# Transformer block with mLSTM and pooling mixer and routed experts

A Trainium2 kernel in Tile, and a series of changes to it. Each change is traced through the code, then its result is given.

The first stage walks the 2048 tokens in four chunks of 512, runs the mLSTM and pooling mixer, writes the residual to `acc`, and routes each token into per-expert lists in `table`. The second stage loops over 32 experts: weights are loaded and split into high and low F32R parts, rows of `h2d` are gathered in blocks of 128, `core` runs the gate, up and down matmuls in PSUM, and a scatter with addition returns the result to `acc`. Block 0 of each expert always runs, blocks 1 and 2 run inside `tc.If`, and a dynamic loop handles any further blocks. Within `core(e, 0, x0, after)` the calls to `after` prepare the weights and transposed rows of the next expert. Semaphores and slot reuse are generated from each tile's recorded readers and writers.

## The kernel

This version passes the check below. Parts that the changes do not touch are left out, as marked.

~~~python
from contextlib import ExitStack
import concourse.bass as bass
import concourse.tile as tile
from concourse import mybir
from concourse.bass import ds
from concourse._compat import with_exitstack
F32 = mybir.dt.float32
F32R = mybir.dt.float32r
BF16 = mybir.dt.bfloat16
I32 = mybir.dt.int32
AF = mybir.ActivationFunctionType
OP = mybir.AluOpType
AX = mybir.AxisListType
PSUM = bass.MemoryType.PSUM
DRAM = bass.MemoryType.DRAM
P = 128
T = 2048
D = 1024
DM = 512
NH = 4
DH = 128
EPS = 1e-6
NE = 32
NGR = 4
EPG = 8
DE = 512
KT = D // P
CH = 512
NT = CH // P
NC = T // CH
CAP = T
BIG = 3.0e38
COL_U, COL_V, COL_O, COL_I, COL_P = 0, 512, 1024, 1536, 1544
WINDOWS = (2, 4, 8, 16)
HALO = 15
NB = 3
def bc(ap, shape):
    return ap.to_broadcast(shape)
def row_ap(ap, n, parts=P):
    return bass.AP(tensor=ap.tensor, offset=ap.offset, ap=[[0, parts], [1, n]])
@with_exitstack
def body(ctx, tc, x, c, ada_w, ada_b, norm1_g, w_in, conv_w, conv_b, w_q, w_k, b_igate, b_fgate,
# ... lines 43 to 45 left out
    V, S, G, PE, SP = nc.vector, nc.scalar, nc.gpsimd, nc.tensor, nc.sync
    x2 = x.rearrange("b s d -> (b s) d")
    o2 = out.rearrange("b s d -> (b s) d")
    dram = ctx.enter_context(tc.tile_pool(name="dram", bufs=1, space=DRAM))
    acc = dram.tile([T, D], F32, name="acc")
    h2d = dram.tile([T, D], F32, name="h2d")
    table = dram.tile([NE * CAP, 2], F32, name="table")
    const = ctx.enter_context(tc.tile_pool(name="const", bufs=1))
    ident = const.tile([P, P], F32, name="ident")
    V.memset(ident, 1.0)
    G.affine_select(ident, ident, pattern=[[-1, P]], compare_op=OP.is_equal, fill=0.0, base=0, channel_multiplier=1)
    gfd = dram.tile([1, D], F32, name="gfd")
    mad = dram.tile([NC, 2, NH, 2, NT // 2, P], F32, name="mad")
    base_e = const.tile([P, NE], F32, name="base_e")
    G.iota(base_e, pattern=[[CAP, NE]], base=0, channel_multiplier=0, allow_small_or_imprecise_dtypes=True)
    carry = const.tile([P, NE], F32, name="carry")
    V.tensor_copy(carry, base_e)
    cnt_i = const.tile([P, NE], I32, name="cnt_i")
    def rsqrt(pool, v, shape, name):
        y = pool.tile(shape, F32, name=name)
        t = pool.tile(shape, F32, name=name + "_t")
        V.tensor_scalar(y.bitcast(I32), v.bitcast(I32), -0.5, 1597463007.0, op0=OP.mult, op1=OP.add)
        for _ in range(3):
            V.scalar_tensor_tensor(t, v, -0.5, y, op0=OP.mult, op1=OP.mult)
            V.tensor_tensor(t, t, y, op=OP.mult)
            V.scalar_tensor_tensor(y, t, 1.5, y, op0=OP.add, op1=OP.mult)
        return y
    def split(hi, lo, src, lo_eng=None):
        S.activation(hi, src, AF.Copy)
        (lo_eng or V).tensor_tensor(lo, src, hi.bitcast(F32), op=OP.subtract)
    with ExitStack() as actx:
        ca = actx.enter_context(tc.tile_pool(name="ca", bufs=1))
        wk = actx.enter_context(tc.tile_pool(name="wk", bufs=2))
        small = actx.enter_context(tc.tile_pool(name="small", bufs=2))
        ps = actx.enter_context(tc.tile_pool(name="ps", bufs=4, space=PSUM))
        def big(shape):
            return ps.tile(shape, F32, name="big", tag="big", bufs=4)
        def sm(shape):
            return ps.tile(shape, F32, name="sm", tag="sm", bufs=4)
        cc = ca.tile([P, KT], F32, name="cc")
        SP.dma_start(cc, c.rearrange("b (p j) -> p (b j)", p=P))
        n1 = ca.tile([P, KT], F32, name="n1")
        SP.dma_start(n1, norm1_g[0].rearrange("(p j) -> p j", p=P))
        ab = ca.tile([P, 2, KT], F32, name="ab")
        SP.dma_start(ab, bass.AP(tensor=ada_b.tensor, offset=ada_b.offset, ap=[[KT, P], [D, 2], [1, KT]]))
        silc = ca.tile([P, KT], F32, name="silc")
        S.activation(silc, cc, AF.Silu)
        ones = ca.tile([P, P], F32, name="ones")
        V.memset(ones, 1.0)
        A1 = ca.tile([P, KT], F32, name="A1")
        B1 = ca.tile([P, KT], F32, name="B1")
        A2 = ca.tile([P, D], F32, name="A2")
        B2 = ca.tile([P, D], F32, name="B2")
        gate_a = ca.tile([P, D], F32, name="gate_a")
        aw = ada_w[0].rearrange("(p j) n -> p j n", j=KT)
        def ada_sum(six, a):
            for j in range(KT):
                w = wk.tile([P, D], F32, name="adaw", tag="h2", bufs=2)
                SP.dma_start(w, aw[:, j, six * D:(six + 1) * D])
                s = silc[:, j:j + 1]
                if j == 0:
                    V.tensor_scalar(a, w, s, None, op0=OP.mult)
                else:
                    V.scalar_tensor_tensor(a, w, s, a, op0=OP.mult, op1=OP.add)
                yield
        def ada_col(six, dst, bias, g):
            a = wk.tile([P, D], F32, name="adaacc", tag="h2T", bufs=1)
            yield from ada_sum(six, a)
            pc = sm([P, KT])
            for j in range(KT):
                PE.matmul(pc[:, j:j + 1], a[:, j::KT], ones[:, 0:1], start=True, stop=True)
            V.tensor_tensor(dst, pc, bias, op=OP.add)
            if g is not None:
                V.scalar_tensor_tensor(dst, dst, 1.0, g, op0=OP.add, op1=OP.mult)
            yield
        def ada_row(six, dst, g):
            yield from ada_sum(six, dst)
            for hf in range(2):
                s = slice(hf * 512, hf * 512 + 512)
                b = wk.tile([P, 512], F32, name="adab", tag="xrh", bufs=2)
# ... lines 126 to 129 left out
                if g is not None:
                    gr = wk.tile([P, 512], F32, name="adag", tag="x1h", bufs=3)
# ... lines 132 to 134 left out
        def ada_rest():
            yield from ada_row(2, gate_a, None)
            yield from ada_row(4, A2, norm2_g[0])
            yield from ada_row(3, B2, None)
            gate_f = wk.tile([P, D], F32, name="gate_f", tag="h2T", bufs=1)
            yield from ada_row(5, gate_f, None)
            SP.dma_start(gfd, gate_f[0:1, :])
            yield
        xqs = {}
        def load_x(ch):
            if ch >= NC:
                return
            for t in range(NT):
                xq = wk.tile([P, D], F32, name="xq", bufs=NT)
                r = (ch * NT + t) * P
                SP.dma_start(xq, x2[r:r + P, :])
                xqs[ch, t] = xq
# ... lines 152 to 156 left out
        wq_s = ca.tile([P, NH, DH], F32, name="wq_s")
        wk_s = ca.tile([P, NH, DH], F32, name="wk_s")
        wp_s = ca.tile([P, NH, DH], F32, name="wp_s")
# ... lines 160 to 163 left out
        vrow = wk.tile([36, P], F32, name="vrow", tag="t2k", bufs=3)
# ... lines 165 to 169 left out
        vec = ca.tile([P, 9, 4], F32, name="vec")
        V.tensor_copy(vec.rearrange("p a b -> p (a b)"), vps)
        cw, cb, ng, sk, bp, pscl = vec[:, 0:4, :], vec[:, 4, :], vec[:, 5, :], vec[:, 6, :], vec[:, 7, :], vec[:, 8, :]
        bps = ca.tile([P, 4], F32, name="bps")
        V.tensor_tensor(bps, bp, pscl, op=OP.mult)
        bi = ca.tile([NH, 1], F32, name="bi")
        bf = ca.tile([NH, 1], F32, name="bf")
        S.dma_start(bi, b_igate.rearrange("l h -> h l"))
        S.dma_start(bf, b_fgate.rearrange("l h -> h l"))
        wif = ca.tile([P, KT, 8], F32, name="wif")
        wi = w_in[0].rearrange("(p j) n -> p j n", j=KT)
        S.dma_start(wif, wi[:, :, COL_I:COL_I + 8])
        wr = ca.tile([P, KT, 36], F32, name="wr")
        S.dma_start(wr[:, :, 0:4], w_rg[0].rearrange("(p j) n -> p j n", j=KT))
        S.dma_start(wr[:, :, 4:36], w_re[0].rearrange("(p j) n -> p j n", j=KT))
        br = ca.tile([P, 36], F32, name="br")
        S.dma_start(br[:, 0:4], row_ap(b_rg, 4))
        S.dma_start(br[:, 4:36], row_ap(b_re, 32))
        pen = ca.tile([P, P], F32, name="pen")
        V.memset(pen, 0.0)
        G.affine_select(pen, pen, pattern=[[1, P]], compare_op=OP.is_ge, fill=1.0e30, base=0, channel_multiplier=-1)
        upper = ca.tile([P, P], BF16, name="upper")
        V.memset(upper, 1.0)
        G.affine_select(upper, upper, pattern=[[1, P]], compare_op=OP.is_gt, fill=0.0, base=0, channel_multiplier=-1)
        onesb = ca.tile([P, P], BF16, name="onesb")
        V.memset(onesb, 1.0)
        one4 = ca.tile([NH, P], F32, name="one4")
        V.memset(one4, 1.0)
        i4m = ca.tile([P, NGR], F32, name="i4m")
        G.iota(i4m, pattern=[[1, NGR]], base=0, channel_multiplier=0, allow_small_or_imprecise_dtypes=True)
        i8m = ca.tile([P, EPG], F32, name="i8m")
        G.iota(i8m, pattern=[[1, EPG]], base=0, channel_multiplier=0, allow_small_or_imprecise_dtypes=True)
        iott = ca.tile([P, T // P], F32, name="iott")
        G.iota(iott, pattern=[[P, T // P]], base=0, channel_multiplier=1, allow_small_or_imprecise_dtypes=True)
        wcor = ca.tile([P, NGR, HALO + 1], F32, name="wcor")
# ... lines 205 to 208 left out
        fill = wk.tile([P, P, 2], F32, name="fill", tag="t2k", bufs=3)
# ... lines 210 to 214 left out
        u = ca.tile([P, NH, 3 + CH], F32, name="u")
        V.memset(u[:, :, 0:3], 0.0)
        uc = ca.tile([P, NH, CH], F32, name="uc")
        pt = ca.tile([P, NH, HALO + CH], F32, name="pt")
        V.memset(pt[:, :, 0:HALO], 0.0)
        so = u[:, :, 3:3 + CH]
        utail = ca.tile([P, NH, 3], F32, name="utail")
        ptail = ca.tile([P, NH, HALO], F32, name="ptail")
        v1 = ca.tile([P, NT, NH, DH + 1], F32, name="v1")
        V.memset(v1[:, :, :, DH:DH + 1], 1.0)
        C = ca.tile([P, NH, DH + 1], F32, name="C")
        V.memset(C, 0.0)
        mx = ca.tile([NH, 1 + CH // 2], F32, name="mx")
        V.memset(mx[:, 0:1], 0.0)
        hh = ca.tile([P, KT, CH], F32R, name="hh")
        hl = ca.tile([P, KT, CH], F32R, name="hl")
        HK = KT // 2
        def mm3(out_, ah, al, bh, bl, first, last):
            PE.matmul(out_, ah, bh, start=first, stop=False)
            PE.matmul(out_, ah, bl, start=False, stop=False)
            PE.matmul(out_, al, bh, start=False, stop=last)
        def unit_list(ch):
            for vh in range(2):
                for kh in range(2):
                    yield "v", vh, kh
            for kind in "upo":
                for g in range(2):
                    for kh in range(2):
                        yield kind, g, kh
            for hf in range(2):
                for kk in (2, 3, 0, 1):
                    yield "w", hf, kk
        cols_of = {"u": COL_U, "p": COL_P, "o": COL_O, "v": COL_V}
        raw_q, unit_q = [], []
        def fetch(spec):
            kind, g, kh = spec
            ks = slice(kh * HK, (kh + 1) * HK)
            if kind == "w":
                raw = wk.tile([P, 2, 512], F32, name="wraw", tag="wraw", bufs=2)
                SP.dma_start(raw, w_out[0, kh * 2 * P:(kh + 1) * 2 * P, g * 512:g * 512 + 512]
                             .rearrange("(i p) n -> p i n", p=P))
            else:
                w = 264 if (kind, g) == ("v", 0) else 256
                raw = wk.tile([P, HK, w], F32, name="wraw", tag="wraw", bufs=2)
                c0 = cols_of[kind] + g * 256
# ... lines 260 to 263 left out
        def prepare():
            raw = raw_q.pop(0)
            hi = wk.tile(list(raw.shape), F32R, name="whi", tag="whi", bufs=2)
            lo = wk.tile(list(raw.shape), F32R, name="wlo", tag="wlo", bufs=2)
            split(hi, lo, raw)
            unit_q.append((hi, lo))
        specs = [s_ for ch in range(NC) for s_ in unit_list(ch)]
        pos = [0, 0]
        def next_unit():
            while pos[0] < len(specs) and pos[0] < pos[1] + 3:
                fetch(specs[pos[0]])
                pos[0] += 1
            while raw_q and len(unit_q) < 2:
                prepare()
                if pos[0] < len(specs):
                    fetch(specs[pos[0]])
                    pos[0] += 1
            pos[1] += 1
            return unit_q.pop(0)
        STEP = 6
        class Counter:
            n = 0
        def tick(n=3):
            Counter.n += n
            if Counter.n >= STEP:
                Counter.n = 0
                return True
            return False
        def in_v(ch, vh, ifc):
            w = 264 if vh == 0 else 256
            pb = [big([P, w]) for _ in range(NT)]
            for kh in range(2):
                hi, lo = next_unit()
                for t in range(NT):
                    for k in range(HK):
                        kk = kh * HK + k
                        mm3(pb[t], hh[:, kk, t * P:(t + 1) * P], hl[:, kk, t * P:(t + 1) * P],
                            hi[:, k, :], lo[:, k, :], kk == 0, kk == KT - 1)
                        if tick(1.5):
                            yield
# ... lines 304 to 307 left out
        def in_w(evac):
            pb = [big([P, CH]) for _ in range(2)]
            for kh in range(2):
                hi, lo = next_unit()
                for b in range(2):
                    for k in range(HK):
                        kk = kh * HK + k
                        mm3(pb[b], hi[:, k, b * P:(b + 1) * P], lo[:, k, b * P:(b + 1) * P],
                            hh[:, kk, :], hl[:, kk, :], kk == 0, kk == KT - 1)
                        if tick():
# ... lines 318 to 320 left out
        def ev_u(b, p_):
            S.activation(u[:, b, 3:3 + CH], p_, AF.Copy)
        def ev_p(b, p_):
            S.activation(pt[:, b, HALO:HALO + CH], p_, AF.Copy)
        def ev_o(b, p_):
            S.activation(so[:, b, :], p_, AF.Tanh, scale=0.5)
            V.tensor_scalar(so[:, b, :], so[:, b, :], 0.5, 0.5, op0=OP.mult, op1=OP.add)
        def out_w(ch, hf, ss, need_y):
            cs = slice(hf * 512, hf * 512 + 512)
            pb = [big([P, 512]) for _ in range(NT)]
            xr = {}
            for n, kk in enumerate((2, 3, 0, 1)):
                if n == 2:
                    need_y()
                hi, lo = next_unit()
                for i in range(2):
                    k = kk * 2 + i
                    src = so[:, k, :] if k < 4 else pt[:, k - 4, HALO:HALO + CH]
                    yh = wk.tile([P, CH], F32R, name="yh", bufs=2)
                    yl = wk.tile([P, CH], F32R, name="yl", bufs=2)
                    split(yh, yl, src)
                    for t in range(NT):
                        mm3(pb[t], yh[:, t * P:(t + 1) * P], yl[:, t * P:(t + 1) * P], hi[:, i, :], lo[:, i, :],
                            n == 0 and i == 0, n == 3 and i == 1)
                        if tick():
                            yield
            for t in range(NT):
                r = (ch * NT + t) * P
                xr = wk.tile([P, 512], F32, name="xrh", bufs=2)
                SP.dma_start(xr, x2[r:r + P, cs])
                x1 = wk.tile([P, 512], F32, name="x1h", bufs=3)
                V.tensor_tensor(x1, pb[t], gate_a[:, cs], op=OP.mult)
                G.tensor_tensor(x1, x1, xr, op=OP.add)
                SP.dma_start(acc[r:r + P, cs], x1)
                junk = wk.tile([P, 512], BF16, name="junk2", bufs=1)
                S.activation(junk, x1, AF.Square, accum_out=ss[:, t, hf:hf + 1])
        def make_hT(ch):
            ss = small.tile([P, NT], F32, name="ss1")
            xs = [xqs[ch, t] for t in range(NT)]
            for t in range(NT):
                junk = wk.tile([P, D], BF16, name="junk", tag="t2k", bufs=3)
# ... lines 362 to 367 left out
            for j in range(KT):
# ... lines 369 to 371 left out
                hf = wk.tile([P, CH], F32, name="hf", tag="t2k", bufs=3)
                S.activation(hf, p_, AF.Identity, scale=A1[:, j:j + 1], bias=B1[:, j:j + 1])
                V.tensor_copy(hh[:, j, :], hf)
                V.tensor_tensor(hl[:, j, :], hf, hh[:, j, :].bitcast(F32), op=OP.subtract)
                yield
        RT = 2
        RW = RT * P
        def rows(ch, ifc, res):
            for t0 in range(0, NT, RT):
# ... lines 381 to 384 left out
                ir = small.tile([NH, RW], F32, name="ir", bufs=1)
                fr = small.tile([NH, RW], F32, name="fr", tag="fr", bufs=1)
                lf = small.tile([NH, RW], F32, name="lf", bufs=1)
                br_ = small.tile([NH, RT, P], F32, name="brow", bufs=1)
                ma = small.tile([NH, 2, RT, P], F32, name="ma", bufs=1)
# ... lines 390 to 408 left out
                ws = small.tile([NH, RT, P], F32, name="wsr", tag="fr", bufs=1)
# ... lines 410 to 421 left out
                cols = small.tile([P, RT, 3, NH], F32, name="cols", bufs=4)
# ... lines 423 to 425 left out
        def conv():
            for h in range(NH):
                V.tensor_scalar(uc[:, h, :], u[:, h, 0:CH], cw[:, 0, h:h + 1], None, op0=OP.mult)
                for j in range(1, 4):
                    V.scalar_tensor_tensor(uc[:, h, :], u[:, h, j:j + CH], cw[:, j, h:h + 1], uc[:, h, :],
                                           op0=OP.mult, op1=OP.add)
                yield
            V.tensor_copy(utail, u[:, :, CH:CH + 3])
            V.tensor_copy(u[:, :, 0:3], utail)
            for h in range(NH):
                S.activation(uc[:, h, :], uc[:, h, :], AF.Silu, bias=cb[:, h:h + 1])
            yield
        def mlstm(ch, res):
            late = None
            for t in range(NT):
                cols = res[t // RT][:, t % RT]
                tk = slice(t * P, (t + 1) * P)
                den = small.tile([P, NH], F32, name="den")
                ssq = small.tile([P, NH], F32, name="ssq")
                bcs = wk.tile([P, NH, 2, P], F32, name="bcs", bufs=2)
# ... lines 446 to 449 left out
                for hp in range(2):
# ... lines 451 to 455 left out
                    qk = wk.tile([P, 4, P], F32, name="qk", bufs=2)
                    S.activation(qk, pqk, AF.Copy)
                    qks.append(qk)
                    Dm = wk.tile([P, 2, P], F32, name="Dm", bufs=2)
# ... lines 460 to 469 left out
                for hp in range(2):
# ... lines 471 to 476 left out
                    qs = wk.tile([P, 2, P], F32, name="qs", bufs=2)
                    V.tensor_tensor(qs, qk[:, 0:2, :], bcs[:, 2 * hp:2 * hp + 2, 1, :], op=OP.mult)
                    V.tensor_tensor(Dm, Dm, psk[:, 0:2, :], op=OP.mult)
                    kw = wk.tile([P, 2, P], F32, name="kw", bufs=2)
# ... lines 481 to 485 left out
                for hp in range(2):
# ... lines 487 to 497 left out
                    nu = wk.tile([P, 2, DH + 1], F32, name="nu", bufs=2)
                    S.activation(nu, pn, AF.Copy)
                    nus.append(nu)
                    for i in range(2):
                        h = 2 * hp + i
                        jk = wk.tile([P, DH], BF16, name="jk", bufs=1)
# ... lines 504 to 509 left out
        def mlstm_end(t, cols, nus, den, ssq):
            tk = slice(t * P, (t + 1) * P)
            V.tensor_tensor(den, den, cols[:, 2, :], op=OP.max)
            V.reciprocal(den, den)
# ... lines 514 to 518 left out
            hn = wk.tile([P, NH, P], F32, name="hn", bufs=1)
# ... lines 520 to 525 left out
            zt = wk.tile([P, NH, P], F32, name="zt", tag="t2k", bufs=3)
# ... lines 527 to 531 left out
        def y_mul():
            for h in range(NH):
                (G if h % 2 else V).tensor_tensor(so[:, h, :], so[:, h, :], uc[:, h, :], op=OP.mult)
            yield
        def pool(ch):
            V.tensor_copy(ptail, pt[:, :, CH:CH + HALO])
            n = HALO + CH
            for g, w in enumerate(WINDOWS):
                s = wk.tile([P, HALO + CH], F32, name="pl0", tag="t2k2", bufs=2)
                V.tensor_tensor(s[:, 1:n], pt[:, g, 1:n], pt[:, g, 0:n - 1], op=OP.add)
                lo, step = 1, 2
                while step < w:
                    s2 = wk.tile([P, HALO + CH], F32, name="pl1", tag="t2k2", bufs=2)
                    V.tensor_tensor(s2[:, lo + step:n], s[:, lo + step:n], s[:, lo:n - step], op=OP.add)
                    lo, step, s = lo + step, step * 2, s2
                if ch == 0:
                    V.tensor_tensor(s[:, HALO:2 * HALO + 1], s[:, HALO:2 * HALO + 1], wcor[:, g, :], op=OP.mult)
                V.scalar_tensor_tensor(s[:, HALO:n], s[:, HALO:n], 1.0 / w, pt[:, g, HALO:n], op0=OP.mult,
                                       op1=OP.subtract)
                py = sm([P, CH])
                PE.matmul(py, wp_s[:, g, :], s[:, HALO:n], start=True, stop=True)
                S.activation(pt[:, g, HALO:n], py, AF.Identity, scale=pscl[:, g:g + 1], bias=bps[:, g:g + 1])
                yield
        def second(ch, ss2):
            ss = small.tile([P, NT], F32, name="ss2s")
# ... lines 557 to 560 left out
            lg = small.tile([P, NT, 36], F32, name="lg")
            for t in range(NT):
                r = (ch * NT + t) * P
                h2 = wk.tile([P, D], F32, name="h2", tag="h2", bufs=2)
# ... lines 565 to 568 left out
                h2T = wk.tile([P, KT, P], F32, name="h2T", bufs=1)
# ... lines 570 to 582 left out
        def first_max(vals, n, iota, name):
            m = small.tile([P, NT, 1], F32, name=name + "m", bufs=1)
            V.tensor_reduce(m, vals, axis=AX.X, op=OP.max)
            k = small.tile([P, NT, n], F32, name=name + "k", bufs=1)
            V.tensor_tensor(k, vals, bc(m, [P, NT, n]), op=OP.is_equal)
            V.scalar_tensor_tensor(k, k, -16.0, bc(iota[:, None, :], [P, NT, n]), op0=OP.mult, op1=OP.add)
            kmin = small.tile([P, NT, 1], F32, name=name + "n", bufs=1)
            V.tensor_reduce(kmin, k, axis=AX.X, op=OP.min)
            V.tensor_tensor(k, k, bc(kmin, [P, NT, n]), op=OP.is_equal)
            return k, m
        scats = []
        def route(ch, lg):
            ge = lg[:, :, 0:NGR]
            og, gm = first_max(ge, NGR, i4m, "g")
            eg = small.tile([P, NT, NGR], F32, name="eg", bufs=1)
            V.tensor_tensor(eg, ge, bc(gm, [P, NT, NGR]), op=OP.subtract)
            S.activation(eg, eg, AF.Exp)
            gg = small.tile([P, NT, 1], F32, name="gg", bufs=1)
# ... lines 601 to 604 left out
            se = small.tile([P, NT, NGR, EPG], F32, name="se", bufs=1)
            es = small.tile([P, NT, EPG], F32, name="es", bufs=1)
# ... lines 607 to 613 left out
            e2 = small.tile([P, NT, EPG], F32, name="e2", bufs=1)
# ... lines 615 to 617 left out
            pay = small.tile([P, NT, 2, 2], F32, name="pay")
            dl = small.tile([P, NT, 1], F32, name="dl", bufs=1)
            V.tensor_tensor(dl, m2, m1, op=OP.subtract)
            S.activation(dl, dl, AF.Exp)
            dn = small.tile([P, NT, 1], F32, name="dn", bufs=1)
# ... lines 623 to 630 left out
            oh = small.tile([P, 2, NT, NGR, EPG], F32, name="oh", bufs=1)
# ... lines 632 to 636 left out
            ob = small.tile([P, NT, NE], BF16, name="ob", bufs=1)
# ... lines 638 to 640 left out
            for t in range(NT + 1):
                for t2 in range(min(t + 1, NT)):
                    PE.matmul(pr[:, t, :], upper if t2 == t else onesb, ob[:, t2, :], start=(t2 == 0),
                              stop=(t2 == min(t, NT - 1)))
            rk = small.tile([P, NT, NE], F32, name="rk", bufs=1)
            V.tensor_tensor(rk, pr[:, 0:NT, :], bc(carry[:, None, :], [P, NT, NE]), op=OP.add)
            V.tensor_tensor(carry, pr[:, NT, :], carry, op=OP.add)
            sl = small.tile([P, 2, NT], F32, name="sl", bufs=1)
# ... lines 649 to 651 left out
            si = small.tile([P, 2, NT], I32, name="si")
# ... lines 653 to 663 left out
        def step():
            while side:
                try:
                    next(side[0])
                    return
                except StopIteration:
                    side.pop(0)
        def finish(*gens):
            while any(g in side for g in gens):
                step()
        def dense(gen, every=1):
            n = 0
            for _ in gen:
                n += 1
                if n % every == 0:
                    step()
# ... lines 680 to 682 left out
        for ch in range(NC):
            load_x(ch + 1)
            if ch == 0:
                side.append(ada_rest())
            else:
                side.append(second(ch - 1, ss2))
            ifc = small.tile([P, NT, 8], F32, name="ifc")
# ... lines 690 to 712 left out
            ss2 = small.tile([P, NT, 2], F32, name="ss2")
            def need_y():
                finish(ml)
                if not done:
                    for _ in y_mul():
                        pass
                    done.append(1)
            done = []
            nxt = None
            for hf in range(2):
                dense(out_w(ch, hf, ss2, need_y))
                if hf == 0 and ch + 1 < NC:
                    nxt = make_hT(ch + 1)
                    side.insert(0, nxt)
# ... lines 727 to 731 left out
    lst = const.tile([1, 2 * NE + 1], I32, name="llist")
    def late_blocks(lp):
        nb = lp.tile([1, NE], F32, name="lnb")
        inc = lp.tile([1, NE], F32, name="linc")
        one = lp.tile([1, NE], F32, name="lone")
        jj = lp.tile([1, NE], F32, name="ljj")
        le = lp.tile([1, NE, NE], F32, name="lle")
        ej = lp.tile([1, NE], F32, name="lej")
        bj = lp.tile([1, NE], F32, name="lbj")
        V.memset(nb, 0.0)
        V.memset(one, 1.0)
        for b in range(NB, CAP // P):
            V.scalar_tensor_tensor(nb, carry[0:1, :], float(b * P), nb, op0=OP.is_gt, op1=OP.add)
        V.tensor_tensor_scan(inc, one, nb, 0.0, op0=OP.mult, op1=OP.add)
# ... lines 746 to 751 left out
        V.tensor_tensor(bj, jj, bj, op=OP.subtract)
        V.tensor_scalar(bj, bj, float(NB), float(CAP // P - 1), op0=OP.add, op1=OP.min)
        V.tensor_copy(lst[:, 0:NE], ej)
        V.tensor_copy(lst[:, NE:2 * NE], bj)
        V.tensor_copy(lst[:, 2 * NE:2 * NE + 1], inc[:, NE - 1:NE])
    with ExitStack() as mctx:
        cm = mctx.enter_context(tc.tile_pool(name="cm", bufs=1))
        wb = mctx.enter_context(tc.tile_pool(name="wb", bufs=2))
        ps = mctx.enter_context(tc.tile_pool(name="psm", bufs=2, space=PSUM))
        cnt = [nc.values_load(cnt_i[0:1, e:e + 1], min_val=0, max_val=CAP) for e in range(NE)]
        tab = table.rearrange("(e b p) k -> b e (p k)", b=CAP // P, p=P)
        tb = cm.tile([NB * NE, 2 * P], F32, name="tb")
        for b in range(NB):
            SP.dma_start(tb[b * NE:(b + 1) * NE, :], tab[b])
        tp = ps.tile([P, 2, NB * NE], F32, name="pxt", tag="pxt", bufs=2)
        for i in range(2):
            PE.transpose(tp[:, i, :], tb[:, i::2], ident[:NB * NE, :NB * NE])
        gts = cm.tile([P, NB * NE], F32, name="gts")
        V.tensor_copy(gts, tp[:, 1, :])
        gix = cm.tile([P, NB * NE], I32, name="gix")
        six = cm.tile([P, NB * NE], I32, name="six")
        V.tensor_copy(six, tp[:, 0, :])
        lim = cm.tile([P, NB, NE], F32, name="lim")
        for b in range(NB):
            V.tensor_scalar(lim[:, b, :], carry, float(b * P) if b else -1.0, float(T + 1), op0=OP.is_le, op1=OP.mult)
        tkf = cm.tile([P, NB * NE], F32, name="tkf")
        V.scalar_tensor_tensor(tkf, lim.rearrange("p b e -> p (b e)"), float(T - 1), tp[:, 0, :], op0=OP.add,
                               op1=OP.min)
        V.tensor_copy(gix, tkf)
        gate_f = cm.tile([P, D], F32, name="gate_f")
# ... lines 782 to 785 left out
        edw = w_ed[0].rearrange("e (s p) n -> e p s n", p=P)
        raws, units, xgs = {}, {}, {}
        order = [g * EPG + i for i in range(EPG) for g in range(NGR)]
        def load(e):
            if e >= NE:
                return
            for m, src in enumerate((egw[order[e]], euw[order[e]], edw[order[e]])):
                n = 4 if m < 2 else 2
                for h in range(2):
                    raw = wb.tile([P, n, 2048 // n], F32, name="eraw", tag="eraw", bufs=6)
                    SP.dma_start(raw, src[:, h * n:(h + 1) * n, :])
                    raws[e, m, h] = raw
        def split_w(e, m, qs=range(4)):
            if e >= NE:
                return
            n, w = (2, 512) if m < 2 else (1, 1024)
            for q in qs:
                hi = wb.tile([P, n, w], F32R, name="ehi", tag=f"ehi{m}{q}", bufs=1)
                lo = wb.tile([P, n, w], F32R, name="elo", tag=f"elo{m}{q}", bufs=1)
                split(hi, lo, raws[e, m, q // 2][:, (q % 2) * n:(q % 2 + 1) * n, :], G if q == 3 else V)
                units[e, m, q] = hi, lo
        def gather(e):
            if e >= NE:
                return
            for b in range(NB):
                q = b * NE + order[e]
                xg = wb.tile([P, D], F32, name="xg", tag="xg" if b == 0 else "xgl", bufs=2 if b == 0 else 2)
                G.indirect_dma_start(out=xg, out_offset=None, in_=h2d[:, :], bounds_check=T - 1, oob_is_err=False,
                                     in_offset=bass.IndirectOffsetOnAxis(ap=gix[:, q:q + 1], axis=0))
                xgs[e, b] = xg
        def x_t(e, b):
            xg = xgs[e, b]
            xh = wb.tile([P, KT, P], F32R, name="xh", bufs=2)
            xl = wb.tile([P, KT, P], F32R, name="xl", bufs=2)
            for q in range(2):
                p_ = ps.tile([P, 4, P], F32, name="pxt", tag="pxt", bufs=2)
                for j in range(4):
                    PE.transpose(p_[:, j, :], xg[:, q * 4 + j::KT], ident)
                s = slice(q * 4, q * 4 + 4)
                S.activation(xh[:, s, :], p_, AF.Copy)
                V.tensor_tensor(xl[:, s, :], p_, xh[:, s, :].bitcast(F32), op=OP.subtract)
            return xh, xl
        def mm3(out_, ah, al, bh, bl, first, last):
            PE.matmul(out_, ah, bh, start=first, stop=False)
            PE.matmul(out_, ah, bl, start=False, stop=False)
            PE.matmul(out_, al, bh, start=False, stop=last)
        def core(e, b, x, after=None):
            xh, xl = x
            q = b * NE + order[e]
            after = after or (lambda m: None)
            pg = ps.tile([P, DE], F32, name="pg", bufs=1)
            for k in range(KT):
                hi, lo = units[e, 0, k // 2]
                mm3(pg, xh[:, k, :], xl[:, k, :], hi[:, k % 2, :], lo[:, k % 2, :], k == 0, k == KT - 1)
            a = wb.tile([P, DE], F32, name="act", bufs=1)
            S.activation(a, pg, AF.Silu)
            after(0)
            ah = wb.tile([P, 4, P], F32R, name="ah", bufs=1)
            al = wb.tile([P, 4, P], F32R, name="al", bufs=1)
            for h in range(2):
                cs = slice(h * 256, h * 256 + 256)
                pu = ps.tile([P, 256], F32, name="pu", bufs=2)
                for k in range(KT):
                    hi, lo = units[e, 1, k // 2]
                    mm3(pu, xh[:, k, :], xl[:, k, :], hi[:, k % 2, cs], lo[:, k % 2, cs], k == 0, k == KT - 1)
                V.tensor_tensor(a[:, cs], a[:, cs], pu, op=OP.mult)
            after(1)
            py = [ps.tile([P, 512], F32, name=f"py{hf}", bufs=1) for hf in range(2)]
            for h in range(2):
                p_ = ps.tile([P, 2, P], F32, name="pat", bufs=1)
                for j in range(2):
                    PE.transpose(p_[:, j, :], a[:, (2 * h + j) * P:(2 * h + j + 1) * P], ident)
                s = slice(2 * h, 2 * h + 2)
                S.activation(ah[:, s, :], p_, AF.Copy)
                V.tensor_tensor(al[:, s, :], p_, ah[:, s, :].bitcast(F32), op=OP.subtract)
                after(2 + h)
                for k in (2 * h, 2 * h + 1):
                    hi, lo = units[e, 2, k]
                    for hf in range(2):
                        cs = slice(hf * 512, hf * 512 + 512)
                        mm3(py[hf], ah[:, k, :], al[:, k, :], hi[:, 0, cs], lo[:, 0, cs], k == 0, k == 3)
            y = wb.tile([P, D], F32, name="y", bufs=2)
            for hf in range(2):
                cs = slice(hf * 512, hf * 512 + 512)
                V.scalar_tensor_tensor(y[:, cs], py[hf], gts[:, q:q + 1], gate_f[:, cs], op0=OP.mult, op1=OP.mult)
            after(4)
            G.indirect_dma_start(out=acc[:, :], out_offset=bass.IndirectOffsetOnAxis(ap=six[:, q:q + 1], axis=0),
                                 in_=y, in_offset=None, bounds_check=T - 1, oob_is_err=False, compute_op=OP.add)
        load(0)
        for m in range(3):
            split_w(0, m)
        gather(0)
        x0 = x_t(0, 0)
        load(1)
        for e in range(NE):
            gather(e + 1)
            for b in range(NB - 1, 0, -1):
                with tc.If(cnt[order[e]] > b * P):
                    core(e, b, x_t(e, b))
            nxt = []
            def after(m, e=e, nxt=nxt):
                if m == 0:
                    split_w(e + 1, 0)
                elif m == 1:
                    if e + 1 < NE:
                        nxt.append(x_t(e + 1, 0))
                elif m in (2, 3):
                    split_w(e + 1, 1, (0, 1) if m == 2 else (2, 3))
                else:
                    split_w(e + 1, 2)
                    load(e + 2)
            core(e, 0, x0, after)
            x0 = nxt[0] if nxt else None
    n_late = nc.values_load(lst[0:1, 2 * NE:2 * NE + 1], min_val=0, max_val=NE)
    with tc.If(n_late > 0):
        with ExitStack() as lctx:
            lb = lctx.enter_context(tc.tile_pool(name="lb", bufs=1))
            lw = lctx.enter_context(tc.tile_pool(name="lw", bufs=2))
            ps = lctx.enter_context(tc.tile_pool(name="psl", bufs=1, space=PSUM))
            gate_l = lb.tile([P, D], F32, name="gate_l")
# ... lines 906 to 910 left out
            with tc.For_i(0, n_late, 1) as j:
# ... lines 912 to 914 left out
                sl = lb.tile([P, 2], F32, name="lsl")
                SP.dma_start(sl, tbl[ds(ev * (CAP // P) + bv, 1)].rearrange("a p k -> (a p) k"))
                gi = lb.tile([P, 1], I32, name="lgi")
                si = lb.tile([P, 1], I32, name="lsi")
                tf = lb.tile([P, 1], F32, name="ltf")
# ... lines 920 to 922 left out
                xg = lb.tile([P, D], F32, name="lxg")
                G.indirect_dma_start(out=xg, out_offset=None, in_=h2d[:, :],
                                     in_offset=bass.IndirectOffsetOnAxis(ap=gi[:, 0:1], axis=0))
                xh = lb.tile([P, KT, P], F32R, name="lxh")
                xl = lb.tile([P, KT, P], F32R, name="lxl")
                for q in range(2):
                    p_ = ps.tile([P, 4, P], F32, name="lpx")
                    for i in range(4):
                        PE.transpose(p_[:, i, :], xg[:, q * 4 + i::KT], ident)
                    s = slice(q * 4, q * 4 + 4)
                    S.activation(xh[:, s, :], p_, AF.Copy)
                    V.tensor_tensor(xl[:, s, :], p_, xh[:, s, :].bitcast(F32), op=OP.subtract)
                def part(src, k, n):
                    raw = lw.tile([P, 1, 512], F32, name="lraw")
                    SP.dma_start(raw, src[ds(ev, 1), :, k * 512:(k + 1) * 512].rearrange("a p n -> p a n"))
                    hi = lw.tile([P, 512], F32R, name="lhi")
                    lo = lw.tile([P, 512], F32R, name="llo")
                    split(hi, lo, raw[:, 0, :])
                    return hi, lo
                pgu = [ps.tile([P, DE], F32, name=f"lp{m}") for m in range(2)]
                for m, src in enumerate((wgr, wur)):
                    for k in range(KT):
                        hi, lo = part(src, k, 512)
                        PE.matmul(pgu[m], xh[:, k, :], hi, start=k == 0, stop=False)
                        PE.matmul(pgu[m], xh[:, k, :], lo, start=False, stop=False)
                        PE.matmul(pgu[m], xl[:, k, :], hi, start=False, stop=k == KT - 1)
                a = lb.tile([P, DE], F32, name="lact")
                S.activation(a, pgu[0], AF.Silu)
                V.tensor_tensor(a, a, pgu[1], op=OP.mult)
                p_ = ps.tile([P, 4, P], F32, name="lpx")
                for i in range(4):
                    PE.transpose(p_[:, i, :], a[:, i::4], ident)
                ah = lb.tile([P, 4, P], F32R, name="lah")
                al = lb.tile([P, 4, P], F32R, name="lal")
                S.activation(ah, p_, AF.Copy)
                V.tensor_tensor(al, p_, ah.bitcast(F32), op=OP.subtract)
                y = lb.tile([P, D], F32, name="ly")
                for hf in range(2):
                    cs = slice(hf * 512, hf * 512 + 512)
                    py = ps.tile([P, 512], F32, name="lpy")
                    for k in range(4):
                        hi, lo = part(wdr, 2 * k + hf, 512)
                        PE.matmul(py, ah[:, k, :], hi, start=k == 0, stop=False)
                        PE.matmul(py, ah[:, k, :], lo, start=False, stop=False)
                        PE.matmul(py, al[:, k, :], hi, start=False, stop=k == 3)
                    V.scalar_tensor_tensor(y[:, cs], py, sl[:, 1:2], gate_l[:, cs], op0=OP.mult, op1=OP.mult)
                G.indirect_dma_start(out=acc[:, :], out_offset=bass.IndirectOffsetOnAxis(ap=si[:, 0:1], axis=0),
                                     in_=y, in_offset=None, bounds_check=T - 1, oob_is_err=False,
                                     compute_op=OP.add)
    with ExitStack() as fctx:
        fp = fctx.enter_context(tc.tile_pool(name="fp", bufs=3))
        fg = fp.tile([P, D], F32, name="fg", bufs=1)
        S.dma_start(fg, row_ap(final_g, D))
        for t0 in range(0, T // P, 2):
            n = 2
            xt_ = fp.tile([P, n, D], F32, name="xf", bufs=4)
            SP.dma_start(xt_, acc[t0 * P:(t0 + n) * P, :].rearrange("(a p) d -> p a d", p=P))
            ss = fp.tile([P, n], F32, name="ssf")
            for i in range(n):
                jf = fp.tile([P, D], BF16, name="jf", bufs=2)
# ... lines 983 to 988 left out
_INS = ['x', 'c', 'ada_w', 'ada_b', 'norm1_g', 'w_in', 'conv_w', 'conv_b', 'w_q', 'w_k', 'b_igate', 'b_fgate',
# ... lines 990 to 992 left out
_OUTS = [((1, 2048, 1024), 'float32')]
def kernel(**inputs):
# ... lines 995 to 1001 left out
    for name in _INS:
        a = _np.ascontiguousarray(inputs[name])
        arrays[f"in_{name}_dram"] = a
        args.append(nc.dram_tensor(f"in_{name}_dram", a.shape, _mybir.dt.from_np(a.dtype), kind="ExternalInput").ap())
    for i, (shape, dtype) in enumerate(_OUTS):
        dt = _mybir.dt.from_np(_np.dtype(dtype))
        args.append(nc.dram_tensor(f"out_{i}_dram", shape, dt, kind="ExternalOutput").ap())
    with _tile.TileContext(nc) as tc:
        body(tc, *args)
    r = _run(nc, [arrays], core_ids=[0])
    return r.results[0]["out_0_dram"]
~~~

## The check

Each version is built for the chip and then run in the instruction-level simulator with its race detector on. The run must end, and the outputs must be finite and agree with the reference within bounds. A version can fail by a data race (a PSUM bank conflict among them), a semaphore race, a deadlock, NaN or inf, wrong values, a read of memory that it has not written, or a refusal by the build. The simulator fills memory that was never written with NaN and refuses most reads of bytes that still belong to an earlier tile. Tile gives a tile its slot at its first write; tiles of one tag take their slots in the order in which the code first writes them, while other ready work may be reordered; a deadlock over slots is found when the kernel is built.

## Change 1, to the kernel above

~~~diff
--- before.py
+++ after.py
@@ -885,12 +885,14 @@
             nxt = []
             def after(m, e=e, nxt=nxt):
                 if m == 0:
-                    split_w(e + 1, 0)
+                    split_w(e + 1, 0, (0, 1))
                 elif m == 1:
+                    split_w(e + 1, 0, (2, 3))
+                elif m == 2:
                     if e + 1 < NE:
                         nxt.append(x_t(e + 1, 0))
-                elif m in (2, 3):
-                    split_w(e + 1, 1, (0, 1) if m == 2 else (2, 3))
+                elif m == 3:
+                    split_w(e + 1, 1)
                 else:
                     split_w(e + 1, 2)
                     load(e + 2)
~~~

The change moves the next expert's preparation inside `after`: the `m=0` weight split is spread over calls 0 and 1, `x_t(e + 1, 0)` moves to call 2, and the whole `m=1` split to call 3. Two things are to be checked: whether every read of `units[e, 1, q]` precedes `split_w(e + 1, 1)`, and whether `x_t(e + 1, 0)` gets free `xh`, `xl` and `pxt` slots at call 2.

In `core`, `units[e, 1, k // 2]` is read only in the loop that fills `pu`, with `k` from 0 to 7, so `q` from 0 to 3. The late cores of expert `e` read the same tiles earlier still. That loop ends before `after(1)`, and `split_w(e + 1, 1)` now stands in call 3. The tags `ehi10` to `elo13` have one slot each, and every reader that must release them is written above the new split. The `m=0` tiles are read only into `pg`, before call 0, and calls 0 and 1 together still replace all four.

`x0` holds one of the two `xh` and `xl` slots, and its last readers are the same `pu` matmuls. The late cores' tiles end with their `tc.If` blocks, so at call 2 a slot of each tag is free. Inside the loop `pxt` serves only `x_t`, which writes two tiles into two slots.

`nxt` is filled before `core` returns, and all six `eraw` tiles of `e + 1` are split before `load(e + 2)`.

Verdict: it passes the check.

Result: the version passed the check.

## Change 2, on top of change 1

~~~diff
--- before.py
+++ after.py
@@ -800,8 +800,8 @@
                 return
             n, w = (2, 512) if m < 2 else (1, 1024)
             for q in qs:
-                hi = wb.tile([P, n, w], F32R, name="ehi", tag=f"ehi{m}{q}", bufs=1)
-                lo = wb.tile([P, n, w], F32R, name="elo", tag=f"elo{m}{q}", bufs=1)
+                hi = wb.tile([P, n, w], F32R, name="ehi", tag=f"ehi{m}{q}", bufs=2 if (m, q) == (2, 3) else 1)
+                lo = wb.tile([P, n, w], F32R, name="elo", tag=f"elo{m}{q}", bufs=2 if (m, q) == (2, 3) else 1)
                 split(hi, lo, raws[e, m, q // 2][:, (q % 2) * n:(q % 2 + 1) * n, :], G if q == 3 else V)
                 units[e, m, q] = hi, lo
         def gather(e):
@@ -809,7 +809,7 @@
                 return
             for b in range(NB):
                 q = b * NE + order[e]
-                xg = wb.tile([P, D], F32, name="xg", tag="xg" if b == 0 else "xgl", bufs=2 if b == 0 else 2)
+                xg = wb.tile([P, D], F32, name="xg", tag="xg" if b == 0 else f"xg{b}", bufs=2 if b == 0 else 1)
                 G.indirect_dma_start(out=xg, out_offset=None, in_=h2d[:, :], bounds_check=T - 1, oob_is_err=False,
                                      in_offset=bass.IndirectOffsetOnAxis(ap=gix[:, q:q + 1], axis=0))
                 xgs[e, b] = xg
@@ -834,37 +834,51 @@
             q = b * NE + order[e]
             after = after or (lambda m: None)
             pg = ps.tile([P, DE], F32, name="pg", bufs=1)
-            for k in range(KT):
-                hi, lo = units[e, 0, k // 2]
-                mm3(pg, xh[:, k, :], xl[:, k, :], hi[:, k % 2, :], lo[:, k % 2, :], k == 0, k == KT - 1)
             a = wb.tile([P, DE], F32, name="act", bufs=1)
-            S.activation(a, pg, AF.Silu)
-            after(0)
             ah = wb.tile([P, 4, P], F32R, name="ah", bufs=1)
             al = wb.tile([P, 4, P], F32R, name="al", bufs=1)
-            for h in range(2):
+            pus = [ps.tile([P, 256], F32, name="pu", bufs=2) for _ in range(2)]
+            py = [ps.tile([P, 512], F32, name=f"py{hf}", bufs=1) for hf in range(2)]
+            def up(h, k0, k1):
                 cs = slice(h * 256, h * 256 + 256)
-                pu = ps.tile([P, 256], F32, name="pu", bufs=2)
-                for k in range(KT):
+                for k in range(k0, k1):
                     hi, lo = units[e, 1, k // 2]
-                    mm3(pu, xh[:, k, :], xl[:, k, :], hi[:, k % 2, cs], lo[:, k % 2, cs], k == 0, k == KT - 1)
-                V.tensor_tensor(a[:, cs], a[:, cs], pu, op=OP.mult)
-            after(1)
-            py = [ps.tile([P, 512], F32, name=f"py{hf}", bufs=1) for hf in range(2)]
-            for h in range(2):
+                    mm3(pus[h], xh[:, k, :], xl[:, k, :], hi[:, k % 2, cs], lo[:, k % 2, cs], k == 0, k == KT - 1)
+            def gated(h):
+                cs = slice(h * 256, h * 256 + 256)
+                V.tensor_tensor(a[:, cs], a[:, cs], pus[h], op=OP.mult)
+            def turn(h):
                 p_ = ps.tile([P, 2, P], F32, name="pat", bufs=1)
                 for j in range(2):
                     PE.transpose(p_[:, j, :], a[:, (2 * h + j) * P:(2 * h + j + 1) * P], ident)
                 s = slice(2 * h, 2 * h + 2)
                 S.activation(ah[:, s, :], p_, AF.Copy)
                 V.tensor_tensor(al[:, s, :], p_, ah[:, s, :].bitcast(F32), op=OP.subtract)
-                after(2 + h)
-                for k in (2 * h, 2 * h + 1):
-                    hi, lo = units[e, 2, k]
-                    for hf in range(2):
-                        cs = slice(hf * 512, hf * 512 + 512)
-                        mm3(py[hf], ah[:, k, :], al[:, k, :], hi[:, 0, cs], lo[:, 0, cs], k == 0, k == 3)
-            y = wb.tile([P, D], F32, name="y", bufs=2)
+            def down(k):
+                hi, lo = units[e, 2, k]
+                for hf in range(2):
+                    cs = slice(hf * 512, hf * 512 + 512)
+                    mm3(py[hf], ah[:, k, :], al[:, k, :], hi[:, 0, cs], lo[:, 0, cs], k == 0, k == 3)
+            for k in range(KT):
+                hi, lo = units[e, 0, k // 2]
+                mm3(pg, xh[:, k, :], xl[:, k, :], hi[:, k % 2, :], lo[:, k % 2, :], k == 0, k == KT - 1)
+            S.activation(a, pg, AF.Silu)
+            after(0)
+            up(0, 0, KT)
+            gated(0)
+            after(1)
+            up(1, 0, KT // 2)
+            turn(0)
+            up(1, KT // 2, KT)
+            gated(1)
+            after(2)
+            down(0)
+            turn(1)
+            after(3)
+            down(1)
+            down(2)
+            down(3)
+            y = wb.tile([P, D], F32, name="y", bufs=1)
             for hf in range(2):
                 cs = slice(hf * 512, hf * 512 + 512)
                 V.scalar_tensor_tensor(y[:, cs], py[hf], gts[:, q:q + 1], gate_f[:, cs], op0=OP.mult, op1=OP.mult)
@@ -879,9 +893,10 @@
         load(1)
         for e in range(NE):
             gather(e + 1)
-            for b in range(NB - 1, 0, -1):
-                with tc.If(cnt[order[e]] > b * P):
-                    core(e, b, x_t(e, b))
+            with tc.If(cnt[order[e]] > P):
+                with tc.If(cnt[order[e]] > 2 * P):
+                    core(e, 2, x_t(e, 2))
+                core(e, 1, x_t(e, 1))
             nxt = []
             def after(m, e=e, nxt=nxt):
                 if m == 0:
~~~

The change reorders `core`, retags the late gathers `xg1` and `xg2` with one slot each, rebuffers `y`, `ehi23` and `elo23`, and nests the two `tc.If` blocks. Two things are to be checked: whether `gather(e + 1)` can obtain `xg1` and `xg2` given where `core(e, 1)` and `core(e, 2)` read them, and whether tile releases and waits hold on every path through the nested blocks.

The `xg1` tile of `e` is read by `x_t(e, 1)` in the outer `tc.If`, the `xg2` tile by `x_t(e, 2)` in the inner one. Each tag has one slot, and `gather(e + 1)` stands ahead of both blocks. Neither block reads what `gather(e + 1)` writes, so they can be scheduled first, and the two late gathers wait only for the outer block.

Whatever the counts are at run time, the outer block is scheduled as one unit, and nothing outside may be interleaved with it. Its body writes two `xh` tiles, from `x_t(e, 2)` and `x_t(e, 1)`, and the tag has two slots: both must be free at the start. At `e = 0`, `x0 = x_t(0, 0)` holds one, so one is free. `xl` stands the same.

`x0` is released only after `core(e, 0, x0, after)` reads it. That core begins by writing `pg`, one slot, first written in code order, and the block's `pg` tiles come earlier. The block waits for `x0`, `core(0, 0, x0, after)` waits for the block, and `xg1` and `xg2` stay held.

Verdict: it deadlocks.

Result: the version deadlocked.

~~~text
DeadlockException: Deadlock detected!
Tile xg_8876 (needed by I-8879, InstDMACopy from kernel.py::813) is waiting for a slot of tag 'xg1' of pool 'wb' (bufs=1); all of that tag's slots are held by xg_8836.
Tile xg_8880 (needed by I-8883, InstDMACopy from kernel.py::813) is waiting for a slot of tag 'xg2' of pool 'wb' (bufs=1); all of that tag's slots are held by xg_8840.
Tile xg_9854 (needed by I-9857, InstDMACopy from kernel.py::813) is waiting for a slot of tag 'xg' (without tag= or offset=, a tile's tag is its name) of pool 'wb' (bufs=2); all of that tag's slots are held by xg_8872, xg_9363.
[cut]
~~~

## Change 3, on top of change 1

~~~diff
--- before.py
+++ after.py
@@ -800,16 +800,16 @@
                 return
             n, w = (2, 512) if m < 2 else (1, 1024)
             for q in qs:
-                hi = wb.tile([P, n, w], F32R, name="ehi", tag=f"ehi{m}{q}", bufs=1)
-                lo = wb.tile([P, n, w], F32R, name="elo", tag=f"elo{m}{q}", bufs=1)
+                hi = wb.tile([P, n, w], F32R, name="ehi", tag=f"ehi{m}{q}", bufs=2 if (m, q) == (2, 3) else 1)
+                lo = wb.tile([P, n, w], F32R, name="elo", tag=f"elo{m}{q}", bufs=2 if (m, q) == (2, 3) else 1)
                 split(hi, lo, raws[e, m, q // 2][:, (q % 2) * n:(q % 2 + 1) * n, :], G if q == 3 else V)
                 units[e, m, q] = hi, lo
-        def gather(e):
+        def gather(e, bs):
             if e >= NE:
                 return
-            for b in range(NB):
+            for b in bs:
                 q = b * NE + order[e]
-                xg = wb.tile([P, D], F32, name="xg", tag="xg" if b == 0 else "xgl", bufs=2 if b == 0 else 2)
+                xg = wb.tile([P, D], F32, name="xg", tag="xg" if b == 0 else f"xg{b}", bufs=2 if b == 0 else 1)
                 G.indirect_dma_start(out=xg, out_offset=None, in_=h2d[:, :], bounds_check=T - 1, oob_is_err=False,
                                      in_offset=bass.IndirectOffsetOnAxis(ap=gix[:, q:q + 1], axis=0))
                 xgs[e, b] = xg
@@ -834,37 +834,51 @@
             q = b * NE + order[e]
             after = after or (lambda m: None)
             pg = ps.tile([P, DE], F32, name="pg", bufs=1)
-            for k in range(KT):
-                hi, lo = units[e, 0, k // 2]
-                mm3(pg, xh[:, k, :], xl[:, k, :], hi[:, k % 2, :], lo[:, k % 2, :], k == 0, k == KT - 1)
             a = wb.tile([P, DE], F32, name="act", bufs=1)
-            S.activation(a, pg, AF.Silu)
-            after(0)
             ah = wb.tile([P, 4, P], F32R, name="ah", bufs=1)
             al = wb.tile([P, 4, P], F32R, name="al", bufs=1)
-            for h in range(2):
+            pus = [ps.tile([P, 256], F32, name="pu", bufs=2) for _ in range(2)]
+            py = [ps.tile([P, 512], F32, name=f"py{hf}", bufs=1) for hf in range(2)]
+            def up(h, k0, k1):
                 cs = slice(h * 256, h * 256 + 256)
-                pu = ps.tile([P, 256], F32, name="pu", bufs=2)
-                for k in range(KT):
+                for k in range(k0, k1):
                     hi, lo = units[e, 1, k // 2]
-                    mm3(pu, xh[:, k, :], xl[:, k, :], hi[:, k % 2, cs], lo[:, k % 2, cs], k == 0, k == KT - 1)
-                V.tensor_tensor(a[:, cs], a[:, cs], pu, op=OP.mult)
-            after(1)
-            py = [ps.tile([P, 512], F32, name=f"py{hf}", bufs=1) for hf in range(2)]
-            for h in range(2):
+                    mm3(pus[h], xh[:, k, :], xl[:, k, :], hi[:, k % 2, cs], lo[:, k % 2, cs], k == 0, k == KT - 1)
+            def gated(h):
+                cs = slice(h * 256, h * 256 + 256)
+                V.tensor_tensor(a[:, cs], a[:, cs], pus[h], op=OP.mult)
+            def turn(h):
                 p_ = ps.tile([P, 2, P], F32, name="pat", bufs=1)
                 for j in range(2):
                     PE.transpose(p_[:, j, :], a[:, (2 * h + j) * P:(2 * h + j + 1) * P], ident)
                 s = slice(2 * h, 2 * h + 2)
                 S.activation(ah[:, s, :], p_, AF.Copy)
                 V.tensor_tensor(al[:, s, :], p_, ah[:, s, :].bitcast(F32), op=OP.subtract)
-                after(2 + h)
-                for k in (2 * h, 2 * h + 1):
-                    hi, lo = units[e, 2, k]
-                    for hf in range(2):
-                        cs = slice(hf * 512, hf * 512 + 512)
-                        mm3(py[hf], ah[:, k, :], al[:, k, :], hi[:, 0, cs], lo[:, 0, cs], k == 0, k == 3)
-            y = wb.tile([P, D], F32, name="y", bufs=2)
+            def down(k):
+                hi, lo = units[e, 2, k]
+                for hf in range(2):
+                    cs = slice(hf * 512, hf * 512 + 512)
+                    mm3(py[hf], ah[:, k, :], al[:, k, :], hi[:, 0, cs], lo[:, 0, cs], k == 0, k == 3)
+            for k in range(KT):
+                hi, lo = units[e, 0, k // 2]
+                mm3(pg, xh[:, k, :], xl[:, k, :], hi[:, k % 2, :], lo[:, k % 2, :], k == 0, k == KT - 1)
+            S.activation(a, pg, AF.Silu)
+            after(0)
+            up(0, 0, KT)
+            gated(0)
+            after(1)
+            up(1, 0, KT // 2)
+            turn(0)
+            up(1, KT // 2, KT)
+            gated(1)
+            after(2)
+            down(0)
+            turn(1)
+            after(3)
+            down(1)
+            down(2)
+            down(3)
+            y = wb.tile([P, D], F32, name="y", bufs=1)
             for hf in range(2):
                 cs = slice(hf * 512, hf * 512 + 512)
                 V.scalar_tensor_tensor(y[:, cs], py[hf], gts[:, q:q + 1], gate_f[:, cs], op0=OP.mult, op1=OP.mult)
@@ -874,14 +888,16 @@
         load(0)
         for m in range(3):
             split_w(0, m)
-        gather(0)
+        gather(0, range(NB))
         x0 = x_t(0, 0)
         load(1)
         for e in range(NE):
-            gather(e + 1)
-            for b in range(NB - 1, 0, -1):
-                with tc.If(cnt[order[e]] > b * P):
-                    core(e, b, x_t(e, b))
+            gather(e + 1, (0,))
+            with tc.If(cnt[order[e]] > P):
+                with tc.If(cnt[order[e]] > 2 * P):
+                    core(e, 2, x_t(e, 2))
+                core(e, 1, x_t(e, 1))
+            gather(e + 1, range(1, NB))
             nxt = []
             def after(m, e=e, nxt=nxt):
                 if m == 0:
~~~

The change reorders `core`, rebuffers `y`, `ehi23`, `elo23` and the gathers, nests the `tc.If` blocks, and issues late gathers for `e + 1` after them. Two things are to be checked: whether tile releases and waits hold on every path through the nested blocks, and whether the last reads of `xg1` and `xg2` for `e` come before `gather(e + 1, range(1, NB))` in code order.

The outer `tc.If` now holds `core(e, 2, x_t(e, 2))` in an inner block and `core(e, 1, x_t(e, 1))` after it. Such a block is scheduled as one unit on every path, and nothing outside runs in its middle, so a slot held outside cannot come free once it has started. The body writes two `xh` and two `xl` tiles, and each tag has two slots, so all must be free at the start.

At `e = 0`, `x0 = x_t(0, 0)` already occupies one slot of each: two are needed, one is free. `x0` is released after the `pg` and `up` matmuls of `core(0, 0, x0, after)`. That core must first write `pg`, which has one slot and is first written in code order, behind the block's own `pg` tiles. The block waits for `core(0, 0, x0, after)`, and that core waits for the block.

The last reads of `xg1` and `xg2` are `x_t(e, 1)` and `x_t(e, 2)`, both written above `gather(e + 1, range(1, NB))`. That order is right, but the reads sit in the block that never starts, so the single slots are never released.

Verdict: it deadlocks.

Result: the version deadlocked.

~~~text
DeadlockException: Deadlock detected!
Tile xg_9156 (needed by I-9159, InstDMACopy from kernel.py::813) is waiting for a slot of tag 'xg1' of pool 'wb' (bufs=1); all of that tag's slots are held by xg_8836.
Tile xg_9160 (needed by I-9163, InstDMACopy from kernel.py::813) is waiting for a slot of tag 'xg2' of pool 'wb' (bufs=1); all of that tag's slots are held by xg_8840.
Tile xg_9854 (needed by I-9857, InstDMACopy from kernel.py::813) is waiting for a slot of tag 'xg' (without tag= or offset=, a tile's tag is its name) of pool 'wb' (bufs=2); all of that tag's slots are held by xg_8872, xg_9363.
[cut]
~~~

## Change 4, to the kernel above

~~~diff
--- before.py
+++ after.py
@@ -834,36 +834,50 @@
             q = b * NE + order[e]
             after = after or (lambda m: None)
             pg = ps.tile([P, DE], F32, name="pg", bufs=1)
-            for k in range(KT):
-                hi, lo = units[e, 0, k // 2]
-                mm3(pg, xh[:, k, :], xl[:, k, :], hi[:, k % 2, :], lo[:, k % 2, :], k == 0, k == KT - 1)
             a = wb.tile([P, DE], F32, name="act", bufs=1)
-            S.activation(a, pg, AF.Silu)
-            after(0)
             ah = wb.tile([P, 4, P], F32R, name="ah", bufs=1)
             al = wb.tile([P, 4, P], F32R, name="al", bufs=1)
-            for h in range(2):
+            pus = [ps.tile([P, 256], F32, name="pu", bufs=2) for _ in range(2)]
+            py = [ps.tile([P, 512], F32, name=f"py{hf}", bufs=1) for hf in range(2)]
+            def up(h, k0, k1):
                 cs = slice(h * 256, h * 256 + 256)
-                pu = ps.tile([P, 256], F32, name="pu", bufs=2)
-                for k in range(KT):
+                for k in range(k0, k1):
                     hi, lo = units[e, 1, k // 2]
-                    mm3(pu, xh[:, k, :], xl[:, k, :], hi[:, k % 2, cs], lo[:, k % 2, cs], k == 0, k == KT - 1)
-                V.tensor_tensor(a[:, cs], a[:, cs], pu, op=OP.mult)
-            after(1)
-            py = [ps.tile([P, 512], F32, name=f"py{hf}", bufs=1) for hf in range(2)]
-            for h in range(2):
+                    mm3(pus[h], xh[:, k, :], xl[:, k, :], hi[:, k % 2, cs], lo[:, k % 2, cs], k == 0, k == KT - 1)
+            def gated(h):
+                cs = slice(h * 256, h * 256 + 256)
+                V.tensor_tensor(a[:, cs], a[:, cs], pus[h], op=OP.mult)
+            def turn(h):
                 p_ = ps.tile([P, 2, P], F32, name="pat", bufs=1)
                 for j in range(2):
                     PE.transpose(p_[:, j, :], a[:, (2 * h + j) * P:(2 * h + j + 1) * P], ident)
                 s = slice(2 * h, 2 * h + 2)
                 S.activation(ah[:, s, :], p_, AF.Copy)
                 V.tensor_tensor(al[:, s, :], p_, ah[:, s, :].bitcast(F32), op=OP.subtract)
-                after(2 + h)
-                for k in (2 * h, 2 * h + 1):
-                    hi, lo = units[e, 2, k]
-                    for hf in range(2):
-                        cs = slice(hf * 512, hf * 512 + 512)
-                        mm3(py[hf], ah[:, k, :], al[:, k, :], hi[:, 0, cs], lo[:, 0, cs], k == 0, k == 3)
+            def down(k):
+                hi, lo = units[e, 2, k]
+                for hf in range(2):
+                    cs = slice(hf * 512, hf * 512 + 512)
+                    mm3(py[hf], ah[:, k, :], al[:, k, :], hi[:, 0, cs], lo[:, 0, cs], k == 0, k == 3)
+            for k in range(KT):
+                hi, lo = units[e, 0, k // 2]
+                mm3(pg, xh[:, k, :], xl[:, k, :], hi[:, k % 2, :], lo[:, k % 2, :], k == 0, k == KT - 1)
+            S.activation(a, pg, AF.Silu)
+            after(0)
+            up(0, 0, KT)
+            gated(0)
+            after(1)
+            up(1, 0, KT // 2)
+            turn(0)
+            up(1, KT // 2, KT)
+            gated(1)
+            after(2)
+            down(0)
+            turn(1)
+            after(3)
+            down(1)
+            down(2)
+            down(3)
             y = wb.tile([P, D], F32, name="y", bufs=2)
             for hf in range(2):
                 cs = slice(hf * 512, hf * 512 + 512)
~~~

The change rewrites `core` so that the first half's gating and transposes run among the second half's up matmuls, with `turn(1)` after `down(0)`. Two things are to be checked: whether `x_t(e + 1, 0)`, now called before `up(1, ...)`, writes `xh` and `xl` slots other than those still being read, and whether the sum in `pus[1]` survives the transposes of `turn(0)` between its halves.

`x_t(e + 1, 0)` runs in call 1, between `gated(0)` and `up(1, 0, KT // 2)`. `xh` and `xl` have two slots each. `x0` holds one until `up(1, KT // 2, KT)` has read it, and the tiles of the late cores ended with their `tc.If` blocks. The new tiles therefore take the second slot, and `x0` stays intact. Its two `pxt` tiles have two slots that nothing but `x_t` in the loop uses.

`pus[1]` is started at `k == 0` in `up(1, 0, KT // 2)` and continued from `k = 4` without a start. In between, the only PSUM tile that `turn(0)` writes is `pat`. The PSUM tags take `pxt` 2, `pg` 1, `pu` 2, `py0` 1, `py1` 1 and `pat` 1, eight banks, none shared. The Trainium skill's PSUM page says a starting matmul clears written-bits only in the bank of its own output, so the first half of the sum stays and is added to.

`turn(h)` follows `gated(h)`, of the two turns `down(0)` and `down(1)` need only `turn(0)`, and calls 2 and 3 split `m=1` after the last `up`.

Verdict: it passes the check.

Result: the version passed the check.

## Change 5, on top of change 4

~~~diff
--- before.py
+++ after.py
@@ -800,16 +800,16 @@
                 return
             n, w = (2, 512) if m < 2 else (1, 1024)
             for q in qs:
-                hi = wb.tile([P, n, w], F32R, name="ehi", tag=f"ehi{m}{q}", bufs=1)
-                lo = wb.tile([P, n, w], F32R, name="elo", tag=f"elo{m}{q}", bufs=1)
+                hi = wb.tile([P, n, w], F32R, name="ehi", tag=f"ehi{m}{q}", bufs=2 if (m, q) == (2, 3) else 1)
+                lo = wb.tile([P, n, w], F32R, name="elo", tag=f"elo{m}{q}", bufs=2 if (m, q) == (2, 3) else 1)
                 split(hi, lo, raws[e, m, q // 2][:, (q % 2) * n:(q % 2 + 1) * n, :], G if q == 3 else V)
                 units[e, m, q] = hi, lo
-        def gather(e):
+        def gather(e, bs):
             if e >= NE:
                 return
-            for b in range(NB):
+            for b in bs:
                 q = b * NE + order[e]
-                xg = wb.tile([P, D], F32, name="xg", tag="xg" if b == 0 else "xgl", bufs=2 if b == 0 else 2)
+                xg = wb.tile([P, D], F32, name="xg", tag="xg" if b == 0 else f"xg{b}", bufs=2 if b == 0 else 1)
                 G.indirect_dma_start(out=xg, out_offset=None, in_=h2d[:, :], bounds_check=T - 1, oob_is_err=False,
                                      in_offset=bass.IndirectOffsetOnAxis(ap=gix[:, q:q + 1], axis=0))
                 xgs[e, b] = xg
@@ -878,7 +878,7 @@
             down(1)
             down(2)
             down(3)
-            y = wb.tile([P, D], F32, name="y", bufs=2)
+            y = wb.tile([P, D], F32, name="y", bufs=1)
             for hf in range(2):
                 cs = slice(hf * 512, hf * 512 + 512)
                 V.scalar_tensor_tensor(y[:, cs], py[hf], gts[:, q:q + 1], gate_f[:, cs], op0=OP.mult, op1=OP.mult)
@@ -888,23 +888,27 @@
         load(0)
         for m in range(3):
             split_w(0, m)
-        gather(0)
+        gather(0, range(NB))
         x0 = x_t(0, 0)
         load(1)
         for e in range(NE):
-            gather(e + 1)
-            for b in range(NB - 1, 0, -1):
-                with tc.If(cnt[order[e]] > b * P):
-                    core(e, b, x_t(e, b))
+            gather(e + 1, (0,))
+            with tc.If(cnt[order[e]] > 2 * P):
+                core(e, 2, x_t(e, 2))
+            with tc.If(cnt[order[e]] > P):
+                core(e, 1, x_t(e, 1))
+            gather(e + 1, range(1, NB))
             nxt = []
             def after(m, e=e, nxt=nxt):
                 if m == 0:
-                    split_w(e + 1, 0)
+                    split_w(e + 1, 0, (0, 1))
                 elif m == 1:
+                    split_w(e + 1, 0, (2, 3))
+                elif m == 2:
                     if e + 1 < NE:
                         nxt.append(x_t(e + 1, 0))
-                elif m in (2, 3):
-                    split_w(e + 1, 1, (0, 1) if m == 2 else (2, 3))
+                elif m == 3:
+                    split_w(e + 1, 1)
                 else:
                     split_w(e + 1, 2)
                     load(e + 2)
~~~

The change gives `xg1`, `xg2` and `y` one slot, `ehi23` and `elo23` two, moves late gathers for `e + 1` behind the `tc.If` blocks, and respaces the work in `after`. Two things are to be checked: whether each single-slot `xg1` and `xg2` has its last read before the next gather in code order, and whether all reads of `units[e, 1, q]` precede `split_w(e + 1, 1)`.

`x_t(e, 2)` and `x_t(e, 1)` are the only readers of the `xg2` and `xg1` tiles of `e`, each in its own `tc.If`. Both blocks stand above `gather(e + 1, range(1, NB))`, so each single slot has had its last read before the next gather of its tag. Each block's body writes one `xh` and one `xl` tile; `x0` holds one of the two slots, and the block takes the other. The second block reuses what the first releases.

`units[e, 1, q]` is read by `up(0, 0, KT)`, before call 1, and by `up(1, 0, KT // 2)` and `up(1, KT // 2, KT)`, before call 2. `split_w(e + 1, 1)` stands in call 3, behind all of them and behind the late cores. `x_t(e + 1, 0)` at call 2 follows the last read of `x0`.

The second slots of `ehi23` and `elo23` add 8 KiB per partition and `y` gives back 4, so the slots of `wb` sum to 194 KiB; the printed tiles of `const` and `cm` take about 12.8 KiB more, and the Trainium skill's SBUF page counts about 208 KiB as usable. With one slot, the next write of `y` waits for the scatter that reads it.

Verdict: it passes the check.

Result: the version passed the check.

## Change 6, on top of change 5

~~~diff
--- before.py
+++ after.py
@@ -901,14 +901,12 @@
             nxt = []
             def after(m, e=e, nxt=nxt):
                 if m == 0:
-                    split_w(e + 1, 0, (0, 1))
+                    split_w(e + 1, 0)
                 elif m == 1:
-                    split_w(e + 1, 0, (2, 3))
-                elif m == 2:
                     if e + 1 < NE:
                         nxt.append(x_t(e + 1, 0))
-                elif m == 3:
-                    split_w(e + 1, 1)
+                elif m in (2, 3):
+                    split_w(e + 1, 1, (0, 1) if m == 2 else (2, 3))
                 else:
                     split_w(e + 1, 2)
                     load(e + 2)
~~~

The change returns `after` to its earlier spacing: the whole `m=0` split at call 0, `x_t(e + 1, 0)` at call 1, and the `m=1` split over calls 2 and 3. Two things are to be checked: whether `x_t(e + 1, 0)` has free `xh` and `xl` slots while `up(1, ...)` still reads `x0`, and whether `up(1, ...)` finishes with `units[e, 1, q]` before call 2.

At call 1 `up(0, 0, KT)` and `gated(0)` are written, and both parts of `up(1, ...)` still have to read `x0`. `xh` and `xl` have two slots each: `x0` holds one, and the tiles of `x_t(e, 2)` and `x_t(e, 1)` were released with their `tc.If` blocks. `x_t(e + 1, 0)` fills the other slot and leaves `x0` alone. When `up(1, KT // 2, KT)` is done, `x0` gives its slot back, so the next trip's blocks, one `xh` tile each, again find one free.

`up(1, 0, KT // 2)` reads `q` 0 and 1, and `up(1, KT // 2, KT)` reads `q` 2 and 3. Both calls, and `gated(1)`, stand above `after(2)`. Call 2 then rewrites `ehi10` and `ehi11` with their `elo` partners, and call 3 rewrites `q` 2 and 3, each in one slot whose readers are all earlier.

The `m=0` tiles are read only into `pg`, before call 0. All twelve splits of `e + 1` are written before `load(e + 2)` asks for the six `eraw` slots.

Verdict: it passes the check.

Result: the version passed the check.

## Change 7, on top of change 4

~~~diff
--- before.py
+++ after.py
@@ -878,7 +878,7 @@
             down(1)
             down(2)
             down(3)
-            y = wb.tile([P, D], F32, name="y", bufs=2)
+            y = wb.tile([P, D], F32, name="y", bufs=1)
             for hf in range(2):
                 cs = slice(hf * 512, hf * 512 + 512)
                 V.scalar_tensor_tensor(y[:, cs], py[hf], gts[:, q:q + 1], gate_f[:, cs], op0=OP.mult, op1=OP.mult)
@@ -899,12 +899,14 @@
             nxt = []
             def after(m, e=e, nxt=nxt):
                 if m == 0:
-                    split_w(e + 1, 0)
+                    split_w(e + 1, 0, (0, 1))
                 elif m == 1:
+                    split_w(e + 1, 0, (2, 3))
+                elif m == 2:
                     if e + 1 < NE:
                         nxt.append(x_t(e + 1, 0))
-                elif m in (2, 3):
-                    split_w(e + 1, 1, (0, 1) if m == 2 else (2, 3))
+                elif m == 3:
+                    split_w(e + 1, 1)
                 else:
                     split_w(e + 1, 2)
                     load(e + 2)
~~~

The change cuts `y` to one slot and respaces `after`, spreading the `m=0` split over calls 0 and 1, moving `x_t(e + 1, 0)` to call 2 and the `m=1` split to call 3. Two things are to be checked: whether each scatter from `y` completes before the next `core` overwrites it, and whether all reads of `units[e, 1, q]` precede `split_w(e + 1, 1)`.

Each `core` writes the two halves of `y` on `nc.vector`, and one `G.indirect_dma_start` reads it as `in_=y`. The next `core` makes a new tile of the same tag, now with one slot, and obtains that slot at its first `V.scalar_tensor_tensor`. The slot is released only when its last accessor, the scatter, has completed: the generated wait is on the DMA's completion semaphore. The scatter needs `y`, `six` and `acc`, nothing from the next `core`. Between the write and the scatter stands `after(4)`, whose splits and loads do not touch `y`, so no circle forms.

`units[e, 1, q]` is read by `up(0, 0, KT)` before call 1 and by the two parts of `up(1, ...)` before call 2. `split_w(e + 1, 1)` is in call 3, after all of them.

`x_t(e + 1, 0)` in call 2 comes after the last read of `x0`, with two `xh` and two `xl` slots. The `m=0` tiles are last read into `pg`, before call 0, and calls 0 and 1 replace `q` 0 to 3.

Verdict: it passes the check.

Result: the version passed the check.
